# A change to a kernel

A Trainium2 kernel in Tile. Each change is traced through the code before it is run; then its result is given, and at the end why.

## The inputs

From the reference program:

~~~python
D_MODEL = 1024
BATCH = 1
SEQ = 512
DEPTH = 2
DEC_BATCH = 8
DEC_SEQ = 8
PAST_LEN = 4096
PAGE_SIZE = 128
D_RNN = D_MODEL
N_RNN_BLOCKS = 16
RNN_BLOCK = D_RNN // N_RNN_BLOCKS
CONV_A_WIDTH = 4
C_LRU = 8.0
D_SC = D_MODEL
CONV_B_WIDTH = 3
PROJ_COLS = D_RNN + 3 * D_SC + 2 * D_MODEL
N_KEYS = 128
N_EXPERTS = N_KEYS * N_KEYS
PEER_HEADS = 8
D_KEY = 256
D_KEY_HALF = D_KEY // 2
TOPK = 16
PEER_BLOCK = 128
EPS = 1e-6
kernel_name = "hybrid_rglru_shortconv_peer_step"
_drawn_inputs = setup_inputs
def setup_inputs(seed: int = 0) -> dict:
    key = jax.random.key(seed)
    ks = jax.random.split(key, 32)
    D = D_MODEL
    f32 = jnp.float32
    def nrm(k, shape, s):
        return jax.random.normal(k, shape, f32) * s
    a0 = jax.random.uniform(ks[18], (DEPTH, D_RNN), f32, 0.9, 0.999)
    a_base = a0 ** (1.0 / C_LRU)
    rg_lambda = jnp.log(a_base) - jnp.log1p(-a_base)
    return {
        'x_prompt': nrm(ks[0], (BATCH, SEQ, D), 1.0),
        'x_sample': nrm(ks[1], (DEC_BATCH, DEC_SEQ, D), 1.0),
        'c_prompt': nrm(ks[2], (BATCH, D), 1.0),
        'c_sample': nrm(ks[3], (DEC_BATCH, D), 1.0),
        'state_conv_a': nrm(ks[4], (DEPTH, DEC_BATCH, CONV_A_WIDTH - 1, D_RNN), 1.0),
        'state_h': nrm(ks[5], (DEPTH, DEC_BATCH, D_RNN), 0.5),
        'state_conv_b': nrm(ks[6], (DEPTH, DEC_BATCH, CONV_B_WIDTH - 1, D_SC), 1.0),
        'w_ada': nrm(ks[7], (DEPTH, D, 6 * D), 0.5 * D ** -0.5),
        'b_ada': nrm(ks[8], (DEPTH, 6 * D), 0.02),
        'norm1': 1.0 + nrm(ks[9], (DEPTH, D), 0.02),
        'norm2': 1.0 + nrm(ks[10], (DEPTH, D), 0.02),
        'w_in': nrm(ks[11], (DEPTH, D, PROJ_COLS), D ** -0.5),
        'conv_a_w': nrm(ks[12], (DEPTH, CONV_A_WIDTH, D_RNN), CONV_A_WIDTH ** -0.5),
        'conv_a_b': nrm(ks[13], (DEPTH, D_RNN), 0.02),
        'rg_w_a': nrm(ks[14], (DEPTH, N_RNN_BLOCKS, RNN_BLOCK, RNN_BLOCK), RNN_BLOCK ** -0.5),
        'rg_b_a': nrm(ks[15], (DEPTH, D_RNN), 0.02),
        'rg_w_x': nrm(ks[16], (DEPTH, N_RNN_BLOCKS, RNN_BLOCK, RNN_BLOCK), RNN_BLOCK ** -0.5),
        'rg_b_x': nrm(ks[17], (DEPTH, D_RNN), 0.02),
        'rg_lambda': rg_lambda,
        'conv_b_w': nrm(ks[19], (DEPTH, CONV_B_WIDTH, D_SC), CONV_B_WIDTH ** -0.5),
        'w_out': nrm(ks[20], (DEPTH, D, D), D ** -0.5),
        'peer_w_q': nrm(ks[21], (DEPTH, D, PEER_HEADS * D_KEY), D ** -0.5),
        'peer_sub_keys': nrm(ks[22], (DEPTH, PEER_HEADS, 2, N_KEYS, D_KEY_HALF), D_KEY_HALF ** -0.5),
        'peer_u': nrm(ks[23], (DEPTH, N_EXPERTS, D), D ** -0.5),
        'peer_v': nrm(ks[24], (DEPTH, N_EXPERTS, D), 0.5 * PEER_HEADS ** -0.5),
        'final_norm': 1.0 + nrm(ks[25], (D,), 0.02),
    }
def setup_inputs(seed=0):
    import zlib
    import numpy as np
    out = dict(_drawn_inputs(seed))
    spreads = {}
    factors = {'norm2': 5.873, 'rg_b_a': 8.0, 'rg_b_x': 6.534, 'final_norm': 2.788}
    for name, (base, spread) in spreads.items():
        noise = np.random.default_rng([zlib.crc32(name.encode()), seed]).standard_normal(out[name].shape)
        drawn = base * np.exp(spread * noise) if base else spread * noise
        out[name] = __import__('jax').numpy.asarray(drawn.astype(out[name].dtype))
    for name, factor in factors.items():
        out[name] = (out[name] * factor).astype(out[name].dtype)
    return out
~~~

## The kernel

This version passes the check below. Parts that the changes do not touch are left out, as marked.

~~~python
import collections
from contextlib import ExitStack
import numpy as np
import concourse.bass as bass
import concourse.tile as tile
from concourse import mybir
from concourse.masks import make_identity
from concourse._compat import with_exitstack
F32 = mybir.dt.float32
F32R = mybir.dt.float32r
BF16 = mybir.dt.bfloat16
F16 = mybir.dt.float16
I32 = mybir.dt.int32
U32 = mybir.dt.uint32
AF = mybir.ActivationFunctionType
ALU = mybir.AluOpType
AX = mybir.AxisListType
P = 128
L = 2
D = 1024
KT = D // P
NP = 512
SB, ST = 8, 8
NS = SB * ST
T = NP + NS
HA = 256
PARTS = [(0, HA), (HA, NP)]
NSEQ = 1 + SB
NEXP = 16384
TD = 384
NT = TD // P
NG = (NP - TD) // 64
NA = 64
NS_ = NA - 16
GI = 8
NCH = TD // 16
EPS = 1e-6
NEG = -3.0e38
GS = 16384.0
LEN = [16 // (a + 1) for a in range(16)]
OFF = [sum(LEN[:a]) for a in range(16)]
NC = sum(LEN)
ROWSETS = [(0, 1), (1, 2), (2, 3), (3, 4), (4, 5), (5, 8), (8, 16)]
AHEAD = 2000
NB = 4
NOW = 0
TROW = 1
PACE = 0.8
NAT = 18
ONPE = (0, 256)
SQ = 4
X1, X2, X3 = 2, 3, 5
EARLY = 20000
BOTH = 5
UAHEAD = 1
RAWS, HIS = 6, 4
ROWS = 5
XTS = 3
WORK = 9
SIDE = (2.5, 3.0)
MPUMP, QRATE, ARATE, BPUMP = 2.5, 0.0, 0.35, (2.9, 1.0)
O_BADA, O_N1, O_N2, O_CAB, O_RBA, O_RBX, O_LAM, O_CAW, O_CBW, NV = 0, 48, 56, 64, 72, 80, 88, 96, 128, 152
@with_exitstack
def hybrid_step(ctx: ExitStack, tc: tile.TileContext, xT, cT, wada, vecs, fnorm, win, wout, wq, swin, swout, swq, subk,
                rgwa, rgwx, bufa, h0, bufb, uT, utab, vtab, o_y, o_ca, o_h, o_cb):
    nc = tc.nc
    V, S, G, PE, SY = nc.vector, nc.scalar, nc.gpsimd, nc.tensor, nc.sync
    cp = ctx.enter_context(tc.tile_pool(name="cp", bufs=1))
    st = ctx.enter_context(tc.tile_pool(name="st", bufs=3))
    ps = ctx.enter_context(tc.tile_pool(name="ps", bufs=2, space=bass.MemoryType.PSUM))
    dr = ctx.enter_context(tc.tile_pool(name="dr", bufs=1, space=bass.MemoryType.DRAM))
    def bank(name):
        return ps.tile([P, 512], F32, tag="bank", bufs=4, name=name)
    def small(name):
        return ps.tile([P, 512], F32, tag="small", bufs=2, name=name)
    def ubank(name):
        return ps.tile([P, 512], F32, tag="u", bufs=2, name=name)
    x = cp.tile([P, KT, T], F32, name="x")
    ss = cp.tile([P, T], F32, name="ss")
    cs = st.tile([P, KT, NSEQ], F32, tag="rows", bufs=ROWS, name="cs")
    vall = cp.tile([P, L, NV], F32, name="vall")
    vts = [vall[:, l, :] for l in range(L)]
    with tc.high_priority(offset=EARLY):
        SY.dma_start(cs, cT)
        SY.dma_start(vall, vecs)
    ident = cp.tile([P, P], F32, name="ident")
    make_identity(nc, ident)
    eye2 = cp.tile([P, 64], F32, name="eye2")
    V.tensor_tensor(out=eye2, in0=ident[:, 0:64], in1=ident[:, 64:128], op=ALU.add)
    ones = cp.tile([P, P], F32, name="ones")
    G.memset(ones, 1.0 / D)
    eps = cp.tile([P, 1], F32, name="eps")
    G.memset(eps, EPS)
    iota2 = cp.tile([P, P, 2], F16, name="iota2")
    G.iota(iota2, pattern=[[1, P], [0, 2]], base=0, channel_multiplier=0, allow_small_or_imprecise_dtypes=True)
    io16 = cp.tile([P, 16], F16, name="io16")
    V.tensor_copy(io16, iota2[:, 0:16, 0])
    offs = cp.tile([P, 16], F16, name="offs")
    doff = cp.tile([P, 16], F16, name="doff")
    for a in range(16):
        G.memset(offs[:, a:a + 1], float(OFF[a]))
        G.memset(doff[:, a:a + 1], float(OFF[a] - OFF[a - 1]) if a else 0.0)
    c32 = cp.tile([P, KT, 32], F32, name="c32")
    G.memset(c32, 0.0)
    V.tensor_copy(c32[:, :, 0:NSEQ], cs)
    sel = cp.tile([P, NSEQ], F32, name="sel")
    V.tensor_tensor(out=sel, in0=ident[:, 0:NSEQ], in1=ident[:, 32:32 + NSEQ], op=ALU.add)
    for j in (64, 96):
        V.tensor_tensor(out=sel, in0=sel, in1=ident[:, j:j + NSEQ], op=ALU.add)
    def split_blk(raw, nm):
        hi = st.tile([P, D], F32R, tag="hi", bufs=HIS, name=f"hi_{nm}")
        lo = st.tile([P, D], F32R, tag="lo", bufs=HIS, name=f"lo_{nm}")
        with tc.high_priority(offset=AHEAD):
            S.activation(hi, raw, AF.Copy)
            anchor[0] = V.tensor_tensor(out=lo, in0=raw, in1=hi.bitcast(F32), op=ALU.subtract).ins
        return hi, lo
    def load_pair(src, nm, ahead=AHEAD):
        raw = [st.tile([P, D], F32, tag="raw", bufs=RAWS, name=f"raw{u}_{nm}") for u in range(2)]
        with tc.high_priority(offset=ahead):
            for u in range(2):
                SY.dma_start(raw[u], src[:, u, :])
        return raw
    def mm_tokens(out, hi, lo, xh, xl, parts=((0, NP),)):
        for c0, c1 in parts:
            for k in range(KT):
                w = slice(k * P, (k + 1) * P)
                for (a, b) in ((hi, xh), (hi, xl), (lo, xh)):
                    PE.matmul(out[:, c0:c1], a[:, w], b[:, k, c0:c1],
                              start=(k == 0 and a is hi and b is xh), stop=(k == KT - 1 and a is lo))
    gtasks = collections.deque()
    credit = [0.0]
    anchor = [None]
    def pump(n):
        credit[0] += n
        while credit[0] >= 1.0 and gtasks:
            with tc.issue_after(anchor[0]):
                gtasks.popleft()()
            credit[0] -= 1.0
        credit[0] = min(credit[0], 1.0)
    mods = {}
    late = []
    def ada(l, chunks, pool=None):
        if l not in mods:
            mods[l] = cp.tile([P, 48, NSEQ], F32, tag="mod", bufs=2, name=f"mod{l}")
        for ch in chunks:
            if pool and ch >= 3:
                both = pool.tile([P, 2, D], F32, tag="both", bufs=BOTH, name=f"both{l}_{ch}")
                with tc.high_priority(offset=EARLY):
                    SY.dma_start(both, wada[l, ch])
                raw = [both[:, 0, :], both[:, 1, :]]
            else:
                raw = load_pair(wada[l, ch], f"ada{l}_{ch}", EARLY if pool else AHEAD)
            pm = small(f"pm{l}_{ch}")
            for k in range(KT):
                j = k % 4
                PE.matmul(pm[j * 32:(j + 1) * 32, 0:256], c32[:, k, :], raw[k // 4][:, j * 256:(j + 1) * 256],
                          start=(k < 4), stop=(k >= 4))
            if pool:
                S.activation(first[:, ch * 256:(ch + 1) * 256], pm[:, 0:256], AF.Copy)
                continue
            ms = st.tile([P, 256], F32, tag="rows", bufs=ROWS, name=f"ms{l}_{ch}")
            S.activation(ms, pm[:, 0:256], AF.Copy)
            settle()
            late.append(lambda l=l, ch=ch, ms=ms: bring(l, ch, 1, ms))
    def bring(l, ch, n, ms):
        pt = small(f"pt{l}_{ch}")
        for q in range(2 * n):
            PE.matmul(pt[:, q * 16:q * 16 + NSEQ], ms[:, q * P:(q + 1) * P], sel, start=True, stop=True)
        V.tensor_tensor(out=mods[l][:, 2 * ch:2 * (ch + n), :],
                        in0=pt[:, 0:32 * n].rearrange("p (q s) -> p q s", s=16)[:, :, 0:NSEQ],
                        in1=vts[l][:, O_BADA + 2 * ch:O_BADA + 2 * (ch + n)].unsqueeze(2)
                        .to_broadcast([P, 2 * n, NSEQ]), op=ALU.add)
    def settle():
        while late:
            late.pop()()
    def squares(pool, tag, k, c0, c1, nm):
        if k == 0:
            S.activation(ss[:, c0:c1], x[:, k, c0:c1], AF.Square)
        else:
            sq = pool.tile([P, T], F32, tag=tag[0], bufs=tag[1], name=f"sq{nm}_{k}_{c0}")
            S.activation(sq[:, c0:c1], x[:, k, c0:c1], AF.Square)
            V.tensor_tensor(out=ss[:, c0:c1], in0=ss[:, c0:c1], in1=sq[:, c0:c1], op=ALU.add)
    def all_squares(c0, n, sq):
        S.activation(sq[:, :, 0:n], x[:, :, c0:c0 + n], AF.Square)
        if c0 not in ONPE:
            V.tensor_reduce(out=ss[:, c0:c0 + n], in_=sq[:, :, 0:n].rearrange("p k t -> p t k"), axis=AX.X, op=ALU.add)
            sq = None
        sums[c0] = (n, sq)
    sums = {}
    def rstd(c0, c1, nm):
        parts = sorted(s for s in sums if c0 <= s < c1)
        pv = (ubank if parts else small)(f"pv{nm}_{c0}")
        for s0 in parts:
            n, sq = sums.pop(s0)
            for k in range(KT if sq is not None else 1):
                PE.matmul(pv[:, s0 - c0:s0 - c0 + n], ones, sq[:, k, 0:n] if sq is not None else ss[:, s0:s0 + n],
                          start=(k == 0), stop=(sq is None or k == KT - 1))
        if not parts:
            PE.matmul(pv[:, 0:c1 - c0], ones, ss[:, c0:c1], start=True, stop=True)
        S.activation(ss[:, c0:c1], pv[:, 0:c1 - c0], AF.Sqrt, bias=eps[:, 0:1])
        V.reciprocal(ss[:, c0:c1], ss[:, c0:c1])
    def scales(pool, mod, nrm, part, nm):
        A = pool.tile([P, KT, NSEQ], F32, tag="A", bufs=1, name=f"A{nm}")
        V.scalar_tensor_tensor(out=A, in0=mod[:, (part + 1) * KT:(part + 2) * KT, :], scalar=1.0,
                               in1=nrm.unsqueeze(2).to_broadcast([P, KT, NSEQ]), op0=ALU.add, op1=ALU.mult)
        return A, mod[:, part * KT:(part + 1) * KT, :]
    def norm_mod(A, B, nm, put, ready=False):
        for c0, c1 in PARTS:
            if c0 == HA:
                settle()
            if not ready:
                rstd(c0, c1, nm)
            for k in range(KT):
                tmp = st.tile([P, NP], F32, tag="rows", bufs=ROWS, name=f"nt{nm}_{k}_{c0}")
                V.scalar_tensor_tensor(out=tmp[:, c0:c1], in0=x[:, k, c0:c1], scalar=A[:, k, 0:1], in1=ss[:, c0:c1],
                                       op0=ALU.mult, op1=ALU.mult)
                put(k, tmp, c0, c1, B[:, k, 0:1])
    def per_seq(v):
        return v.unsqueeze(3).to_broadcast([P, KT, SB, ST])
    def norm_samples(out, A, B):
        out4 = by_step(out)
        V.tensor_tensor(out=out, in0=x[:, :, NP:T], in1=ss[:, NP:T].unsqueeze(1).to_broadcast([P, KT, NS]), op=ALU.mult)
        V.tensor_tensor(out=out4, in0=out4, in1=per_seq(A[:, :, 1:NSEQ]), op=ALU.mult)
        V.tensor_tensor(out=out4, in0=out4, in1=per_seq(B[:, :, 1:NSEQ]), op=ALU.add)
    def by_step(v):
        return v.rearrange("p k (b t) -> p k b t", b=SB)
    def split_shift(hi, lo, tmp, shift):
        S.activation(hi, tmp, AF.Identity, bias=shift)
        V.scalar_tensor_tensor(out=lo, in0=tmp, scalar=shift, in1=hi.bitcast(F32), op0=ALU.add, op1=ALU.subtract)
    def split_whole(hi, lo, src):
        S.activation(hi, src, AF.Copy)
        V.tensor_tensor(out=lo, in0=src, in1=hi.bitcast(F32), op=ALU.subtract)
    def decay_rates():
        lam = vall[:, :, O_LAM:O_LAM + KT]
        cc, cn, chf, e, z, z2 = (cp.tile([P, L, KT], F32, name=n) for n in ("cc", "cn", "chf", "e", "z", "z2"))
# ... lines 236 to 251 left out
    def mixer(l, vt, mod):
        with tc.tile_pool(name=f"hn{l}", bufs=1) as hn, tc.tile_pool(name=f"mg{l}", bufs=1) as mg:
            hnh, hnl = (hn.tile([P, KT, NP], F32R, tag=n, bufs=1, name=f"{n}{l}") for n in ("hnh", "hnl"))
            mgf = mg.tile([P, KT, NP], F32, name="mgf")
            with tc.tile_pool(name=f"mx{l}", bufs=1) as mx:
                mixer_in(l, vt, mod, mx, hnh, hnl, mgf)
            mgh, mgl = (hn.tile([P, KT, NP], F32R, tag=t, bufs=1, name=f"{n}{l}")
# ... lines 259 to 262 left out
            for pr in range(KT // 2):
                raw = load_pair(wout[l, pr], f"wo{l}_{pr}")
                ks = (2 * pr, 2 * pr + 1)
                hl = [split_blk(raw[u], f"wo{l}_{ks[u]}") for u in range(2)]
                for c0, c1 in PARTS if pr == KT // 2 - 1 else ((0, NP),):
                    for u, k in enumerate(ks):
                        po = bank(f"po{l}_{k}_{c0}")
                        mm_tokens(po, *hl[u], mgh, mgl, ((c0, c1),))
# ... lines 271 to 273 left out
    def mixer_in(l, vt, mod, mx, hnh, hnl, mgf):
        rgs = [[mx.tile([P, P], F32, name=f"rg{l}_{n}_{m}") for m in range(2)] for n in range(4)]
        ba = mx.tile([P, KT, SB, 3], F32, name="ba")
        hz = mx.tile([P, KT, SB], F32, name="hz")
        bb = mx.tile([P, KT, SB, 2], F32, name="bb")
        ca_o = mx.tile([P, KT, NSEQ, 3], F32, name="ca_o")
        h_o = mx.tile([P, KT, NSEQ], F32, name="h_o")
        cb_o = mx.tile([P, KT, NSEQ, 2], F32, name="cb_o")
        xp = mx.tile([P, NP + 3], F32, name="xp")
        up = mx.tile([P, NP + 2], F32, name="up")
        cn, chf = (d[:, l, :] for d in decay)
        A, B = scales(mx, mod, vt[:, O_N1:O_N1 + KT], 0, f"a{l}")
# ... lines 286 to 296 left out
        def work(nm, shape=(NP,)):
            return mx.tile([P, *shape], F32, tag="w", bufs=WORK, name=f"{nm}{l}")
        def load_rg(c, pair):
            for t_, d_ in zip(pair, (rgwa, rgwx)):
                for h in range(2):
                    SY.dma_start(t_[h * 64:(h + 1) * 64, h * 64:(h + 1) * 64], d_[l, h][:, c, :])
        chain = samples(l, vt, mod, mx, A, B, work, load_rg, rgs[2:], (ba, hz, bb), (ca_o, h_o, cb_o))
        steps = [0.0]
        def beside():
            if todo:
                n = todo.pop(0)
                ada(n // 24, [n % 24])
            steps[0] += SIDE[l]
            while steps[0] >= 1.0:
                steps[0] -= 1.0
                if next(chain, None) is None:
                    steps[0] = -1e9
            if steps[0] < -1.0:
                pump(MPUMP)
        todo = list(range(8, 48 - NB)) if l == 0 else []
        for c in range(KT):
            blks = []
            rga, rgx = rgs[c % 2]
            load_rg(c, rgs[c % 2])
            def proj(g):
                if g % 2 == 0:
                    raw = load_pair(win[l, 3 * c + g // 2], f"wi{l}_{c}_{g}")
                    blks.extend([raw[0], raw[1]])
                hi, lo = split_blk(blks[g], f"wi{l}_{c}_{g}")
                o = bank(f"pj{l}_{c}_{g}")
                mm_tokens(o, hi, lo, hnh, hnl, PARTS if c == 0 and g < 2 else ((0, NP),))
                beside()
                return o
            def v(off, n=1):
                return vt[:, off + c * n:off + (c + 1) * n]
            pa = proj(0)
            S.activation(xp[:, 3:3 + NP], pa, AF.Copy)
            S.activation(ca_o[:, c, 0, :], xp[:, NP:NP + 3], AF.Copy)
            xc = work(f"xc{c}_")
# ... lines 336 to 345 left out
            for (o, w, b) in ((r, rga, O_RBA), (gi, rgx, O_RBX)):
                pg = (small if o is r else ubank)(f"pg{l}_{c}_{b}")
                PE.matmul(pg, w, xc, start=True, stop=True)
                S.activation(o, pg, AF.Sigmoid, bias=v(b))
            pgb = proj(2)
            sgb = work(f"sgb{c}_")
# ... lines 352 to 364 left out
            V.tensor_tensor(out=sga, in0=sga, in1=h, op=ALU.mult)
            pc = proj(3)
            cg = work(f"cg{c}_")
            S.activation(cg, pc, AF.Copy)
            pxs = proj(4)
            V.tensor_tensor(out=up[:, 2:2 + NP], in0=cg, in1=pxs, op=ALU.mult)
# ... lines 371 to 381 left out
        for _ in chain:
            pass
        settle()
        SY.dma_start(o_ca[l], ca_o)
        SY.dma_start(o_h[l], h_o)
        SY.dma_start(o_cb[l], cb_o)
    def samples(l, vt, mod, mx, A1, B1, work, load_rg, rgs, state, new):
# ... lines 389 to 392 left out
        def product(src, lhs, nm, put):
# ... lines 394 to 402 left out
            tm = st.tile([P, 512], F32, tag="rows", bufs=ROWS, name=f"tm{l}_{nm}")
# ... lines 404 to 409 left out
        def halves(v):
            return v.rearrange("p (r q) t -> p r q t", r=2)
        def given(pt):
            return pt.rearrange("p (q r t) -> p r q t", q=4, r=2)
        def evict(out, func):
            return lambda pt: S.activation(halves(out), given(pt), func)
        def over(v):
            return v.unsqueeze(2).to_broadcast([P, KT, NS])
        def taps(out, src, off, n):
            out4 = by_step(out)
            w = vt[:, off:off + KT * n].rearrange("p (k w) -> p k w", w=n)
            tmp = work(f"tap{off}_", grid)
            for j in range(n):
                o = out4 if j == 0 else by_step(tmp)
                V.tensor_tensor(out=o, in0=src[:, :, :, j:j + ST],
                                in1=w[:, :, j:j + 1].unsqueeze(3).to_broadcast([P, KT, SB, ST]), op=ALU.mult)
                if j:
                    V.tensor_tensor(out=out, in0=out, in1=tmp, op=ALU.add)
# ... lines 428 to 432 left out
        xs = mx.tile([P, KT, SB, ST + 3], F32, tag="sx", bufs=1, name=f"xs{l}")
        V.tensor_copy(xs[:, :, :, 0:3], ba)
        def put_xa(pt):
            for r in range(2):
                S.activation(xs[:, 4 * r:4 * r + 4, :, 3:3 + ST],
                             given(pt)[:, r].rearrange("p q (b t) -> p q b t", b=SB), AF.Copy)
# ... lines 439 to 450 left out
        for o, pg, b in ((r, pgs[0], O_RBA), (gi, pgs[1], O_RBX)):
# ... lines 452 to 457 left out
        S.activation(r, r, AF.Tanh, scale=-0.5)
# ... lines 459 to 462 left out
        ah = mx.tile([P, KT, SB], F32, name="ah")
# ... lines 464 to 477 left out
        us = mx.tile([P, KT, SB, ST + 2], F32, tag="sx", bufs=1, name=f"us{l}")
        V.tensor_copy(us[:, :, :, 0:2], bb)
        cg = work("scg", grid)
        yield from product(swin[l, 3], hs, "cg", evict(cg, AF.Copy))
        def put_u(pt):
            for r_ in range(2):
                q = slice(4 * r_, 4 * r_ + 4)
                V.tensor_tensor(out=us[:, q, :, 2:2 + ST], in0=by_step(cg)[:, q],
                                in1=given(pt)[:, r_].rearrange("p q (b t) -> p q b t", b=SB), op=ALU.mult)
# ... lines 487 to 505 left out
        xt = st.tile([P, D], F32, tag="xt", bufs=XTS, name=f"xts{l}")
        token_rows(xt, h2, f"s{l}")
        sv, si = mx.tile([P, 8, 16], F32, name="svs"), mx.tile([P, 8, 16], U32, name="sis")
        for j in range(2):
            qt = work(f"sqt{j}_")
            yield from product(swq[l, j], h2, f"wq{j}", lambda pt: S.activation(qt, pt, AF.Copy))
            sk = st.tile([P, 4, 2, P], F32, tag="rows", bufs=ROWS, name=f"sks{l}_{j}")
# ... lines 513 to 525 left out
        gidx, gate, dot = (cp.tile([P, 1, 4, 16], t, tag=n, bufs=1, name=f"{n}{l}")
                           for n, t in (("gidxs", I32), ("gates", F32), ("dots", F32)))
        ii, jj = (mx.tile([P, 4, 16], F32, name=n) for n in ("iis", "jjs"))
        flat = "p h k -> p (h k)"
        combine(mx, sv.rearrange("p (h a) k -> p h a k", a=2), si.rearrange("p (h a) k -> p h a k", a=2), 4, f"s{l}",
                gate[:, 0], ii.rearrange(flat), jj.rearrange(flat), lambda us_: None, wide_pool=st)
        V.scalar_tensor_tensor(out=jj, in0=ii, scalar=float(P), in1=jj, op0=ALU.mult, op1=ALU.add)
        V.tensor_scalar(out=gidx[:, 0], in0=jj, scalar1=float(l * NEXP), scalar2=None, op0=ALU.add)
        work_of = Gathered(f"s{l}", gidx, gate, dot, {0: xt})
        work_of.first(0, range(4))
        work_of.second(1, lambda g, acc: finish_samples(l, mod, acc))
        yield 1
    def finish_samples(l, mod, acc):
        pf = small(f"pfs{l}")
        for k in range(KT):
            PE.matmul(pf[:, k * 64:(k + 1) * 64], acc[:, k * P:(k + 1) * P], eye2, start=True, stop=True)
        tmp = st.tile([P, KT, SB, ST], F32, tag="rows", bufs=ROWS, name=f"fin{l}")
        V.tensor_tensor(out=tmp, in0=pf.rearrange("p (k b t) -> p k b t", k=KT, b=SB),
                        in1=per_seq(mod[:, 5 * KT:6 * KT, 1:NSEQ]), op=ALU.mult)
        V.tensor_tensor(out=x[:, :, NP:T], in0=x[:, :, NP:T], in1=tmp.rearrange("p k b t -> p k (b t)"), op=ALU.add)
        all_squares(NP, NS, st.tile([P, KT, P], F32, tag="rows", bufs=ROWS, name=f"sqs{l}"))
    def token_rows(xt, src, nm):
        for q in range(2):
            pt = small(f"pxt{nm}_{q}")
            for kk in range(4):
                k = 4 * q + kk
                for h in (0, 64):
                    PE.matmul(pt[h:h + 64, kk * P:(kk + 1) * P], src[:, k, :], ident, start=True, stop=True)
            S.activation(xt[:, q * 512:(q + 1) * 512], pt, AF.Copy)
    class Gathered:
        def __init__(self, nm, gidx, gate, dot, xt):
            self.nm, self.gidx, self.gate, self.dot, self.xt, self.acc = nm, gidx, gate, dot, xt, {}
        def rows_of(self, tab, nm, g, h, k):
            rt = st.tile([P, D], F32, tag="rows", bufs=ROWS, name=f"{nm}{self.nm}_{g}_{h}_{k}")
            G.indirect_dma_start(out=rt, out_offset=None, in_=tab,
                                 in_offset=bass.IndirectOffsetOnAxis(ap=self.gidx[:, g, h, k:k + 1], axis=0))
            return rt
        def udot(self, g, h, k):
            ur = self.rows_of(utab, "ur", g, h, k)
            V.tensor_tensor_reduce(out=ur, in0=ur, in1=self.xt[g], scale=1.0, scalar=0.0, op0=ALU.mult, op1=ALU.add,
                                   accum_out=self.dot[:, g, h, k:k + 1])
        def weigh(self):
            flat = "p g h k -> p (g h k)"
            S.activation(self.dot, self.dot, AF.Gelu)
            V.tensor_tensor(out=self.dot.rearrange(flat), in0=self.dot.rearrange(flat), in1=self.gate.rearrange(flat),
                            op=ALU.mult)
        def vsum(self, g, h, k):
            vr = self.rows_of(vtab, "vr", g, h, k)
            w = self.dot[:, g, h, k:k + 1]
            if h == 0 and k == 0:
                self.acc[g] = st.tile([P, D], F32, tag="xt", bufs=XTS, name=f"acc{self.nm}_{g}")
                V.tensor_scalar(out=self.acc[g], in0=vr, scalar1=w, scalar2=None, op0=ALU.mult)
            else:
                V.scalar_tensor_tensor(out=self.acc[g], in0=vr, scalar=w, in1=self.acc[g], op0=ALU.mult, op1=ALU.add)
        def first(self, g, heads):
            gtasks.extend([lambda h=h, k=k: self.udot(g, h, k) for h in heads for k in range(16)])
        def second(self, n, finish):
            gtasks.append(self.weigh)
            for g in range(n):
                gtasks.extend([lambda g=g, h=h, k=k: self.vsum(g, h, k) for h in range(4) for k in range(16)])
                gtasks.append(lambda g=g: finish(g, self.acc[g]))
    def peer(l, vt, mod):
        g2 = mod[:, 5 * KT:6 * KT, :]
        gd = [dr.tile([P, P, 16], F32, name=f"gd{l}_{n}") for n in range(NCH)]
        ad = [dr.tile([P, 2, TD], F32, name=f"ad{l}_{n}") for n in range(NS_ // 2)]
        with tc.tile_pool(name=f"pg{l}", bufs=1) as pg:
            h2h = pg.tile([P, NT + 1, KT, P], F32R, name="h2h")
            h2l = pg.tile([P, NT + 1, KT, P], F32R, name="h2l")
            gidx, gate, dot = (cp.tile([P, NG, 4, 16], t, tag=n, bufs=1, name=f"{n}{l}")
                               for n, t in (("gidx", I32), ("gate", F32), ("dot", F32)))
            work_of = Gathered(f"p{l}", gidx, gate, dot, {})
            def u_mm(i, hi, lo):
                pu = (ubank if i < NA else small)(f"pu{l}_{i}")
                for k in range(KT):
                    w = slice(k * P, (k + 1) * P)
                    for (a, b) in ((hi, h2h), (hi, h2l), (lo, h2h)):
                        PE.matmul(pu[:, 0:TD], a[:, w], b[:, 0:NT, k, :],
                                  start=(k == 0 and a is hi and b is h2h), stop=(k == KT - 1 and a is lo))
                return pu
            def finish(g, acc):
                pf = small(f"pf{l}_{g}")
                for k in range(KT):
                    PE.matmul(pf[:, k * 64:(k + 1) * 64], acc[:, k * P:(k + 1) * P], eye2, start=True, stop=True)
                c0 = TD + 64 * g
                for k in range(KT):
                    V.scalar_tensor_tensor(out=x[:, k, c0:c0 + 64], in0=pf[:, k * 64:(k + 1) * 64],
                                           scalar=g2[:, k, 0:1], in1=x[:, k, c0:c0 + 64], op0=ALU.mult, op1=ALU.add)
            sl = [pg.tile([P, 4, P], F16, name=f"sl{l}_{t}") for t in range(NT)]
            with tc.tile_pool(name=f"pa{l}", bufs=1) as pa:
                svd = [pa.tile([P, 16, 16], F32, name=f"svd{t}") for t in range(NT)]
                sid = [pa.tile([P, 16, 16], U32, name=f"sid{t}") for t in range(NT)]
                with tc.tile_pool(name=f"pq{l}", bufs=1) as pq:
                    queries(l, vt, mod, pq, h2h, h2l, svd, sid, work_of)
                work_of.second(NG, finish)
                with tc.tile_pool(name=f"pk{l}", bufs=1) as pk:
                    dense_slots(l, pk, svd, sid, sl)
            with tc.tile_pool(name=f"pc{l}", bufs=1) as pc:
                with tc.tile_pool(name=f"pr{l}", bufs=1) as pr:
                    res = phase_a(l, pg, pc, pr, sl, gd, ad, u_mm)
                with tc.tile_pool(name=f"pb{l}", bufs=1) as pb:
                    phase_b(l, pg, pc, pb, g2, gd, ad, res, u_mm, h2h, h2l)
    def topk_half(pool, sv, si, sc, nm, tick):
        V.max(out=sv[:, 0:8], in_=sc)
        V.max_index(out=si[:, 0:8], in_max=sv[:, 0:8], in_values=sc)
        s2 = pool.tile([P, P], F32, tag="s2", bufs=2, name=f"s2{nm}")
        V.match_replace(out=s2, in_to_replace=sv[:, 0:8], in_values=sc, imm_value=NEG)
        V.max(out=sv[:, 8:16], in_=s2)
        V.max_index(out=si[:, 8:16], in_max=sv[:, 8:16], in_values=s2)
        tick(1.0)
    def combine(pool, sv4, si4, nh, nm, gate, ii, jj, tick, gscale=None, bufs=1, wide_pool=None):
        n = nh * 16
        cand = pool.tile([P, nh, NC], F32, tag="cand", bufs=bufs, name=f"cand{nm}")
# ... lines 638 to 643 left out
        fv = pool.tile([P, nh, 16], F32, tag="fv", bufs=bufs, name=f"fv{nm}")
        fi = pool.tile([P, nh, 16], U32, tag="fi", bufs=bufs, name=f"fi{nm}")
        for h in range(nh):
            V.max(out=fv[:, h, 0:8], in_=cand[:, h, :])
            V.max_index(out=fi[:, h, 0:8], in_max=fv[:, h, 0:8], in_values=cand[:, h, :])
            c2 = pool.tile([P, NC], F32, tag="c2", bufs=2, name=f"c2{nm}_{h}")
# ... lines 650 to 653 left out
        ex = pool.tile([P, nh, 16], F32, tag="ex", bufs=bufs, name=f"ex{nm}")
        sm = pool.tile([P, nh], F32, tag="sm", bufs=bufs, name=f"sm{nm}")
        V.tensor_tensor(out=ex, in0=fv, in1=fv[:, :, 0:1].to_broadcast([P, nh, 16]), op=ALU.subtract)
        S.activation(ex, ex, AF.Exp)
        sif = pool.tile([P, nh, 2, 16], F16, tag="sif", bufs=bufs, name=f"sif{nm}")
        V.tensor_copy(sif, si4)
        dsi = pool.tile([P, nh, 16], F16, tag="dsi", bufs=bufs, name=f"dsi{nm}")
        V.tensor_copy(dsi[:, :, 0:1], sif[:, :, 0, 0:1])
        V.tensor_tensor(out=dsi[:, :, 1:16], in0=sif[:, :, 0, 1:16], in1=sif[:, :, 0, 0:15], op=ALU.subtract)
        pf = pool.tile([P, n], F16, tag="pf", bufs=bufs, name=f"pf{nm}")
        V.tensor_copy(pf, fi.rearrange("p h k -> p (h k)"))
        if wide_pool is None:
            eqpr = pool.tile([P, 2, n, 16], F16, tag="wide", bufs=bufs, name=f"eq{nm}")
        else:
            eqpr = wide_pool.tile([P, 2, n, 16], F16, tag="rows", bufs=ROWS, name=f"eq{nm}")
        eq, pr = eqpr[:, 0], eqpr[:, 1]
        t8 = pool.tile([P, n, 8], F16, tag="half", bufs=bufs, name=f"t8{nm}")
        bo = pool.tile([P, n], F16, tag="bo", bufs=bufs, name=f"bo{nm}")
        def rows(out):
            V.tensor_tensor(out=t8, in0=pr[:, :, 0:8], in1=pr[:, :, 8:16], op=ALU.add)
            V.tensor_tensor(out=t8[:, :, 0:4], in0=t8[:, :, 0:4], in1=t8[:, :, 4:8], op=ALU.add)
            V.tensor_tensor(out=t8[:, :, 0:2], in0=t8[:, :, 0:2], in1=t8[:, :, 2:4], op=ALU.add)
            V.tensor_tensor(out=out.unsqueeze(2), in0=t8[:, :, 0:1], in1=t8[:, :, 1:2], op=ALU.add)
            tick(0.2 * nh)
# ... lines 678 to 686 left out
        V.tensor_tensor(out=pr4, in0=eq4, in1=dsi.unsqueeze(2).to_broadcast(heads), op=ALU.mult)
        rows(ii)
        V.tensor_tensor(out=eq, in0=bo.unsqueeze(2).to_broadcast(wide), in1=io16.unsqueeze(1).to_broadcast(wide),
                        op=ALU.is_equal)
        V.tensor_tensor(out=pr4, in0=eq4, in1=sif[:, :, 1, :].unsqueeze(2).to_broadcast(heads), op=ALU.mult)
        tick(0.4 * nh)
        rows(jj)
        V.tensor_reduce(out=sm, in_=ex, axis=AX.X, op=ALU.add)
        V.reciprocal(sm, sm)
        if gscale is not None:
            V.tensor_scalar(out=sm, in0=sm, scalar1=gscale, scalar2=None, op0=ALU.mult)
        V.tensor_tensor(out=gate, in0=ex, in1=sm.unsqueeze(2).to_broadcast([P, nh, 16]), op=ALU.mult)
    def queries(l, vt, mod, pq, h2h, h2l, svd, sid, work_of):
        keep = pq.tile([P, KT, NP - TD], F32, name="keep")
        svg = pq.tile([P, NG, 8, 16], F32, name="svg")
        sig = pq.tile([P, NG, 8, 16], U32, name="sig")
        def tick(us):
            pump(QRATE * us)
        def put(k, tmp, c0, c1, shift):
            ts, src = slice(c0 // P, c1 // P), tmp[:, c0:c1].rearrange("p (a t) -> p a t", t=P)
            split_shift(h2h[:, ts, k, :], h2l[:, ts, k, :], src, shift)
            if c1 > TD:
                S.activation(keep[:, k, :], tmp[:, TD:NP], AF.Identity, bias=shift)
        norm_mod(*scales(pq, mod, vt[:, O_N2:O_N2 + KT], 3, f"b{l}"), f"b{l}", put)
        if l == 0:
            ada(1, range(24 - NB, 24))
            settle()
        for m in range(8):
            raw = load_pair(wq[l, m], f"wq{l}_{m}")
            sk = pq.tile([P, 2, P], F32, tag="sk", bufs=2, name=f"sk{l}_{m}")
            SY.dma_start(sk, subk[l, m])
            sg = pq.tile([P, NG * P], F32, tag="sg", bufs=2, name=f"sg{l}_{m}")
            sd = pq.tile([P, 2, TD], F32, tag="sd", bufs=2, name=f"sd{l}_{m}")
            qts = []
            for u in range(2):
                hp = m + 8 * u
                hi, lo = split_blk(raw[u], f"wq{l}_{hp}")
                pqs = bank(f"pq{l}_{hp}")
                for t0, t1 in ((0, 2), (2, 4)) if m == 0 else ((0, 4),):
                    for k in range(KT):
                        w = slice(k * P, (k + 1) * P)
                        for (a, b) in ((hi, h2h), (hi, h2l), (lo, h2h)):
                            PE.matmul(pqs[:, t0 * P:t1 * P], a[:, w], b[:, t0:t1, k, :],
                                      start=(k == 0 and a is hi and b is h2h), stop=(k == KT - 1 and a is lo))
                qt = pq.tile([P, NP], F32, tag="qt", bufs=2, name=f"qt{l}_{hp}")
                S.activation(qt, pqs, AF.Copy)
                qts.append(qt)
                if u:
                    pgs = small(f"pgs{l}_{m}")
                    for g in range(NG):
                        for w in range(2):
                            PE.matmul(pgs[w * 64:(w + 1) * 64, g * P:(g + 1) * P],
                                      qts[w][:, TD + 64 * g:TD + 64 * g + 64], sk[:, w, :], start=True, stop=True)
                    S.activation(sg, pgs[:, 0:NG * P], AF.Copy)
                pd = small(f"pd{l}_{hp}")
                for t in range(NT):
                    PE.matmul(pd[:, t * P:(t + 1) * P], qt[:, t * P:(t + 1) * P], sk[:, u, :], start=True, stop=True)
                S.activation(sd[:, u, :], pd[:, 0:TD], AF.Copy)
            for g in range(NG):
                topk_half(pq, svg[:, g, m, :], sig[:, g, m, :], sg[:, g * P:(g + 1) * P], f"g{l}_{m}_{g}", tick)
            if m == TROW:
                for g in range(NG):
                    work_of.xt[g] = st.tile([P, D], F32, tag="xt", bufs=XTS, name=f"xt{l}_{g}")
                    token_rows(work_of.xt[g], keep[:, :, g * 64:(g + 1) * 64], f"{l}_{g}")
            if m % 2:
                h = m // 2
                ii = pq.tile([P, NG, 16], F32, tag="ii", bufs=1, name=f"iig{l}_{h}")
                jj = pq.tile([P, NG, 16], F32, tag="jj", bufs=1, name=f"jjg{l}_{h}")
                combine(pq, svg[:, :, m - 1:m + 1, :], sig[:, :, m - 1:m + 1, :], NG, f"g{l}_{h}",
                        work_of.gate[:, :, h, :], ii.rearrange("p g k -> p (g k)"), jj.rearrange("p g k -> p (g k)"),
                        tick)
                V.scalar_tensor_tensor(out=jj, in0=ii, scalar=float(P), in1=jj, op0=ALU.mult, op1=ALU.add)
                V.tensor_scalar(out=work_of.gidx[:, :, h, :], in0=jj, scalar1=float(l * NEXP), scalar2=None, op0=ALU.add)
                for g in range(NG):
                    work_of.first(g, (h,))
            for u in range(2):
                for t in range(NT):
                    topk_half(pq, svd[t][:, m + 8 * u, :], sid[t][:, m + 8 * u, :], sd[:, u, t * P:(t + 1) * P],
                              f"d{l}_{m}_{u}_{t}", tick)
    def dense_slots(l, pk, svd, sid, sl):
        for t in range(NT):
            ii, jj, gg, gl = (pk.tile([P, P], F32, tag=n, bufs=2, name=f"{n}d{l}_{t}") for n in ("ii", "jj", "gg", "gl"))
            gh = pk.tile([P, P], F16, tag="gh", bufs=2, name=f"ghd{l}_{t}")
            combine(pk, svd[t].rearrange("p (h a) k -> p h a k", a=2), sid[t].rearrange("p (h a) k -> p h a k", a=2),
                    8, f"d{l}_{t}", gg.rearrange("p (h k) -> p h k", h=8), ii, jj, lambda us: pump(ARATE * us),
                    gscale=GS, bufs=2)
            V.tensor_copy(gh, gg)
            V.tensor_tensor(out=gl, in0=gg, in1=gh, op=ALU.subtract)
            V.tensor_tensor(out=gg, in0=gg, in1=gl, op=ALU.subtract)
            pt = small(f"ptd{l}_{t}")
            for n, s_ in enumerate((ii, jj, gg, gl)):
                PE.transpose(pt[:, n * P:(n + 1) * P], s_, ident)
            S.activation(sl[t].rearrange("p a b -> p (a b)"), pt, AF.Copy)
    def phase_a(l, pg, pc, pa, sl, gd, ad, u_mm):
        def tick(us):
            pump(ARATE * us)
        def slot(t, a, c0):
            return sl[t][:, a, c0:c0 + 4].rearrange("p (g n) -> p g n", n=2).unsqueeze(2).to_broadcast([P, 2, P, 2])
        def gate_piece(t, ch):
            n = t * 8 + ch
            pool, tag = (pc, "at") if n % 2 and n < NAT else (pa, "stg")
            stg = pool.tile([P, P, 16], F32, tag=tag, bufs=2, name=f"stg{l}_{t}_{ch}")
            for q in range(4):
                c0 = ch * 16 + q * 4
                oh = []
                for a in range(2):
                    o = pa.tile([P, 2, P, 2], F16, tag=f"oh{a}", bufs=1 + a, name=f"oh{a}{l}_{t}_{c0}")
# ... lines 794 to 796 left out
                A = pa.tile([P, 2, 2, P, 2], F16, tag="A", bufs=2, name=f"A{l}_{t}_{c0}")
# ... lines 798 to 801 left out
                for n in range(4):
                    for z in range(2):
                        PE.matmul(pgm[:, n * P:(n + 1) * P], oh[1][:, n // 2, :, n % 2], A[:, z, n // 2, :, n % 2],
                                  start=(z == 0), stop=(z == 1))
                S.activation(stg[:, :, 4 * q:4 * q + 4].rearrange("p i t -> p t i"),
                             pgm.rearrange("p (t i) -> p t i", i=P), AF.Copy, scale=1.0 / GS)
            S.dma_start(gd[t * 8 + ch], stg)
        tasks = []
        for t in range(NT):
            tasks += [(9.0, lambda t=t, ch=ch: gate_piece(t, ch)) for ch in range(8)]
        total = sum(c for c, _ in tasks)
        ti, done = 0, 0.0
        res = {}
        for pr in range(NA // 2):
            raw = load_pair(uT[l, pr], f"u{l}_{pr}")
            i0 = 2 * pr // GI * GI
            if 2 * pr < NS_:
                ao = pg.tile([P, 2, TD], F32, tag="ao", bufs=2, name=f"ao{l}_{pr}")
            else:
                if i0 not in res:
                    res[i0] = pc.tile([P, GI, TD], F32, tag="at", bufs=2, name=f"at{l}_{i0}")
                ao = res[i0][:, 2 * pr - i0:2 * pr - i0 + 2, :]
            for u in range(2):
                i = 2 * pr + u
                hi, lo = split_blk(raw[u], f"u{l}_{i}")
                pu = u_mm(i, hi, lo)
                S.activation(ao[:, u, :], pu[:, 0:TD], AF.Gelu)
            if 2 * pr < NS_:
                S.dma_start(ad[pr], ao)
            while ti < len(tasks) and done <= total * (pr + 1) / (NA // 2 * PACE):
                done += tasks[ti][0]
                with tc.high_priority(offset=NOW):
                    tasks[ti][1]()
                ti += 1
        while ti < len(tasks):
            with tc.high_priority(offset=NOW):
                tasks[ti][1]()
            ti += 1
        return res
    def phase_b(l, pg, pc, pb, g2, gd, ad, res, u_mm, h2h, h2l):
        pv = []
        for t in range(NT):
            pv.append([(bank if t < 2 else ubank)(f"pvo{l}_{t}_{q}") for q in range(2)])
        wht, wlt = (h_[:, NT, :, :].rearrange("p k t -> p (k t)") for h_ in (h2h, h2l))
        order = list(range(NA, P, GI)) + list(range(NS_, NA, GI)) + list(range(0, NS_, GI))
        def meet(pair):
            i0, pr = pair
            uraw = load_pair(uT[l, i0 // 2 + pr], f"ub{l}_{i0}_{pr}")
            ao = pg.tile([P, 2, TD], F32, tag="ao", bufs=2, name=f"ao{l}_{i0 + 2 * pr}")
            for u in range(2):
                i = i0 + 2 * pr + u
                hi, lo = split_blk(uraw[u], f"ub{l}_{i}")
                pu = u_mm(i, hi, lo)
                S.activation(ao[:, u, :], pu[:, 0:TD], AF.Gelu)
            return ao
        def products(t, n, wh, wl, vh, vl):
            tk = slice(t * P, (t + 1) * P)
            for (a, b) in ((wh, vh), (wh, vl), (wl, vh)):
                for q in range(2):
                    PE.matmul(pv[t][q], a[:, tk], b[:, q * 512:(q + 1) * 512],
                              start=(n == 0 and a is wh and b is vh), stop=(n == P - 1 and a is wl))
        pairs = [(i0, pr) for i0 in order for pr in range(GI // 2)]
        acts = {}
        gt = at = None
        for n, (i0, pr) in enumerate(pairs):
            for p_ in pairs[n:n + 1 + UAHEAD]:
                if p_[0] >= NA and p_ not in acts:
                    acts[p_] = meet(p_)
            if n == P // 2 - SQ:
                S.activation(pb.tile([P, 1], F32, name="spare"), eps, AF.Sqrt)
            if pr == 0:
                gt = pb.tile([P, NCH, GI, 16], F32, tag="gt", bufs=2, name=f"gt{l}_{i0}")
                for c in range(NCH):
                    SY.dma_start(gt[:, c], gd[c][:, i0:i0 + GI, :])
                at = res.get(i0)
                if i0 < NS_:
                    at = pc.tile([P, GI, TD], F32, tag="at", bufs=2, name=f"at{l}_{i0}")
                    for c in range(GI // 2):
                        SY.dma_start(at[:, 2 * c:2 * c + 2, :], ad[i0 // 2 + c])
            vraw = load_pair(vtab[l * NEXP + (i0 + 2 * pr) * P:l * NEXP + (i0 + 2 * pr + 2) * P, :]
                             .rearrange("(a j) d -> j a d", a=2), f"v{l}_{i0}_{pr}")
            for u in range(2):
                i = i0 + 2 * pr + u
                w = acts[(i0, pr)][:, u, :] if at is None else at[:, i - i0, :]
                vh, vl = split_blk(vraw[u], f"v{l}_{i}")
                wh, wl = (w_[:, u * TD:(u + 1) * TD] for w_ in (wht, wlt))
                V.tensor_tensor(out=w.rearrange("p (n t) -> p n t", t=16), in0=w.rearrange("p (n t) -> p n t", t=16),
                                in1=gt[:, :, i - i0, :], op=ALU.mult)
                S.activation(wh, w, AF.Copy)
                V.tensor_tensor(out=wl, in0=w, in1=wh.bitcast(F32), op=ALU.subtract)
                for t in range(NT):
                    products(t, 2 * n + u, wh, wl, vh, vl)
                pump(BPUMP[i0 < NA])
        for _ in range(1000):
            pump(1)
        ys, sq = (pb.tile([P, NT, KT, P], F32, tag="gt", bufs=2, name=f"{n_}{l}") for n_ in ("ys", "sq"))
        all_squares(TD, P, sq[:, 1])
        for t in range(NT):
            yt = ys[:, t].rearrange("p k t -> p (k t)")
            for q in range(2):
                S.activation(yt[:, q * 512:(q + 1) * 512], pv[t][q], AF.Copy)
            cols = slice(t * P, (t + 1) * P)
            for q in range(2):
                pt = small(f"pyt{l}_{t}_{q}")
                for kk in range(4):
                    k = 4 * q + kk
# ... lines 908 to 914 left out
    for l in range(L):
        vt = vts[l]
        if l == 0:
            with tc.tile_pool(name="ia", bufs=1) as ia:
                first = ia.tile([P, D * 2], F32, name="first")
# ... lines 920 to 934 left out
    with tc.tile_pool(name="fp", bufs=1) as fp:
        fn = fp.tile([P, KT], F32, name="fn")
        SY.dma_start(fn, fnorm)
        y = fp.tile([P, KT, T], F32, name="y")
# ... lines 939 to 945 left out
def _chan(a):
    a = np.moveaxis(a, -1, 0)
    a = a.reshape((KT, P) + a.shape[1:])
    return np.swapaxes(a, 0, 1)
# ... lines 950 to 957 left out
    def pm(v, lead=()):
        return v.reshape(L, -1, P).transpose(0, 2, 1)
# ... lines 960 to 978 left out
    def state(a):
        return f(np.stack([_chan(a[l]) for l in range(L)], 0))
# ... lines 981 to 986 left out
_OUTS = [(P, KT, T), (L, P, KT, NSEQ, 3), (L, P, KT, NSEQ), (L, P, KT, NSEQ, 2)]
def kernel(**inputs):
# ... lines 989 to 992 left out
    for name, a in _layout(inputs).items():
        arrays[f"in_{name}_dram"] = a
        args.append(nc.dram_tensor(f"in_{name}_dram", a.shape, mybir.dt.from_np(a.dtype), kind="ExternalInput").ap())
    for n, shape in enumerate(_OUTS):
        args.append(nc.dram_tensor(f"out_{n}_dram", shape, F32, kind="ExternalOutput").ap())
# ... lines 998 to 1009 left out
~~~

## The check

Each version is built for the chip and then run in the instruction-level simulator with its race detector on. The run must end, and the outputs must be finite and agree with the reference within bounds. A version can fail by a data race, a semaphore race, a deadlock, NaN or inf, wrong values, a read of memory that it has not written, or a refusal by the build. The simulator fills memory that was never written with NaN and refuses most reads of bytes that still belong to an earlier tile. Tile gives a tile its slot at its first write; tiles of one tag take their slots in the order in which the code first writes them, while other ready work may be reordered; a deadlock over slots is found when the kernel is built.

## Change 1, to the kernel above

~~~diff
--- before.py
+++ after.py
@@ -30,7 +30,7 @@
 TD = 384
 NT = TD // P
 NG = (NP - TD) // 64
-NA = 64
+NA = 72
 NS_ = NA - 16
 GI = 8
 NCH = TD // 16
@@ -42,9 +42,9 @@
 NC = sum(LEN)
 ROWSETS = [(0, 1), (1, 2), (2, 3), (3, 4), (4, 5), (5, 8), (8, 16)]
 AHEAD = 2000
-NB = 4
 NOW = 0
 TROW = 1
+TIES = (14, 18, 22)
 PACE = 0.8
 NAT = 18
 ONPE = (0, 256)
@@ -57,8 +57,8 @@
 ROWS = 5
 XTS = 3
 WORK = 9
-SIDE = (2.5, 3.0)
-MPUMP, QRATE, ARATE, BPUMP = 2.5, 0.0, 0.35, (2.9, 1.0)
+SIDE = (3.0, 3.5)
+MPUMP, QRATE, ARATE, BPUMP = 2.5, 0.0, 0.3, (3.0, 1.0)
 O_BADA, O_N1, O_N2, O_CAB, O_RBA, O_RBX, O_LAM, O_CAW, O_CBW, NV = 0, 48, 56, 64, 72, 80, 88, 96, 128, 152
 @with_exitstack
 def hybrid_step(ctx: ExitStack, tc: tile.TileContext, xT, cT, wada, vecs, fnorm, win, wout, wq, swin, swout, swq, subk,
@@ -304,8 +304,7 @@
         steps = [0.0]
         def beside():
             if todo:
-                n = todo.pop(0)
-                ada(n // 24, [n % 24])
+                ada(l, [todo.pop(0)])
             steps[0] += SIDE[l]
             while steps[0] >= 1.0:
                 steps[0] -= 1.0
@@ -313,7 +312,7 @@
                     steps[0] = -1e9
             if steps[0] < -1.0:
                 pump(MPUMP)
-        todo = list(range(8, 48 - NB)) if l == 0 else []
+        todo = list(range(8, 24)) if l == 0 else []
         for c in range(KT):
             blks = []
             rga, rgx = rgs[c % 2]
@@ -594,14 +593,27 @@
             gidx, gate, dot = (cp.tile([P, NG, 4, 16], t, tag=n, bufs=1, name=f"{n}{l}")
                                for n, t in (("gidx", I32), ("gate", F32), ("dot", F32)))
             work_of = Gathered(f"p{l}", gidx, gate, dot, {})
+            ends = {}
             def u_mm(i, hi, lo):
                 pu = (ubank if i < NA else small)(f"pu{l}_{i}")
                 for k in range(KT):
                     w = slice(k * P, (k + 1) * P)
                     for (a, b) in ((hi, h2h), (hi, h2l), (lo, h2h)):
-                        PE.matmul(pu[:, 0:TD], a[:, w], b[:, 0:NT, k, :],
-                                  start=(k == 0 and a is hi and b is h2h), stop=(k == KT - 1 and a is lo))
+                        ends[i] = PE.matmul(pu[:, 0:TD], a[:, w], b[:, 0:NT, k, :],
+                                            start=(k == 0 and a is hi and b is h2h),
+                                            stop=(k == KT - 1 and a is lo)).ins
                 return pu
+            def activations(pr, ao):
+                raw = load_pair(uT[l, pr], f"u{l}_{pr}")
+                for u in range(2):
+                    i = 2 * pr + u
+                    hi, lo = split_blk(raw[u], f"u{l}_{i}")
+                    pu = u_mm(i, hi, lo)
+                    S.activation(ao[:, u, :], pu[:, 0:TD], AF.Gelu)
+            def spilled(pr):
+                ao = pg.tile([P, 2, TD], F32, tag="ao", bufs=2, name=f"ao{l}_{pr}")
+                activations(pr, ao)
+                S.dma_start(ad[pr], ao)
             def finish(g, acc):
                 pf = small(f"pf{l}_{g}")
                 for k in range(KT):
@@ -618,10 +630,12 @@
                     queries(l, vt, mod, pq, h2h, h2l, svd, sid, work_of)
                 work_of.second(NG, finish)
                 with tc.tile_pool(name=f"pk{l}", bufs=1) as pk:
-                    dense_slots(l, pk, svd, sid, sl)
+                    for pr in range(TIES[-1] // 2 + 1):
+                        spilled(pr)
+                    dense_slots(l, pk, svd, sid, sl, ends)
             with tc.tile_pool(name=f"pc{l}", bufs=1) as pc:
                 with tc.tile_pool(name=f"pr{l}", bufs=1) as pr:
-                    res = phase_a(l, pg, pc, pr, sl, gd, ad, u_mm)
+                    res = phase_a(l, pg, pc, pr, sl, gd, activations, spilled)
                 with tc.tile_pool(name=f"pb{l}", bufs=1) as pb:
                     phase_b(l, pg, pc, pb, g2, gd, ad, res, u_mm, h2h, h2l)
     def topk_half(pool, sv, si, sc, nm, tick):
@@ -708,9 +722,7 @@
             if c1 > TD:
                 S.activation(keep[:, k, :], tmp[:, TD:NP], AF.Identity, bias=shift)
         norm_mod(*scales(pq, mod, vt[:, O_N2:O_N2 + KT], 3, f"b{l}"), f"b{l}", put)
-        if l == 0:
-            ada(1, range(24 - NB, 24))
-            settle()
+        settle()
         for m in range(8):
             raw = load_pair(wq[l, m], f"wq{l}_{m}")
             sk = pq.tile([P, 2, P], F32, tag="sk", bufs=2, name=f"sk{l}_{m}")
@@ -763,7 +775,7 @@
                 for t in range(NT):
                     topk_half(pq, svd[t][:, m + 8 * u, :], sid[t][:, m + 8 * u, :], sd[:, u, t * P:(t + 1) * P],
                               f"d{l}_{m}_{u}_{t}", tick)
-    def dense_slots(l, pk, svd, sid, sl):
+    def dense_slots(l, pk, svd, sid, sl, ends):
         for t in range(NT):
             ii, jj, gg, gl = (pk.tile([P, P], F32, tag=n, bufs=2, name=f"{n}d{l}_{t}") for n in ("ii", "jj", "gg", "gl"))
             gh = pk.tile([P, P], F16, tag="gh", bufs=2, name=f"ghd{l}_{t}")
@@ -774,10 +786,11 @@
             V.tensor_tensor(out=gl, in0=gg, in1=gh, op=ALU.subtract)
             V.tensor_tensor(out=gg, in0=gg, in1=gl, op=ALU.subtract)
             pt = small(f"ptd{l}_{t}")
-            for n, s_ in enumerate((ii, jj, gg, gl)):
-                PE.transpose(pt[:, n * P:(n + 1) * P], s_, ident)
+            with tc.issue_after(ends[TIES[t]]):
+                for n, s_ in enumerate((ii, jj, gg, gl)):
+                    PE.transpose(pt[:, n * P:(n + 1) * P], s_, ident)
             S.activation(sl[t].rearrange("p a b -> p (a b)"), pt, AF.Copy)
-    def phase_a(l, pg, pc, pa, sl, gd, ad, u_mm):
+    def phase_a(l, pg, pc, pa, sl, gd, activations, spilled):
         def tick(us):
             pump(ARATE * us)
         def slot(t, a, c0):
@@ -812,22 +825,17 @@
         total = sum(c for c, _ in tasks)
         ti, done = 0, 0.0
         res = {}
-        for pr in range(NA // 2):
-            raw = load_pair(uT[l, pr], f"u{l}_{pr}")
+        for pr in range(TIES[-1] // 2 + 1, NA // 2):
             i0 = 2 * pr // GI * GI
             if 2 * pr < NS_:
-                ao = pg.tile([P, 2, TD], F32, tag="ao", bufs=2, name=f"ao{l}_{pr}")
+                spilled(pr)
             else:
                 if i0 not in res:
                     res[i0] = pc.tile([P, GI, TD], F32, tag="at", bufs=2, name=f"at{l}_{i0}")
-                ao = res[i0][:, 2 * pr - i0:2 * pr - i0 + 2, :]
-            for u in range(2):
-                i = 2 * pr + u
-                hi, lo = split_blk(raw[u], f"u{l}_{i}")
-                pu = u_mm(i, hi, lo)
-                S.activation(ao[:, u, :], pu[:, 0:TD], AF.Gelu)
-            if 2 * pr < NS_:
-                S.dma_start(ad[pr], ao)
+                activations(pr, res[i0][:, 2 * pr - i0:2 * pr - i0 + 2, :])
+            if l + 1 < L and pr % 3:
+                with tc.high_priority(offset=AHEAD):
+                    ada(l + 1, range(pr - pr // 3 - 1, min(pr - pr // 3, 24)))
             while ti < len(tasks) and done <= total * (pr + 1) / (NA // 2 * PACE):
                 done += tasks[ti][0]
                 with tc.high_priority(offset=NOW):
@@ -837,6 +845,7 @@
             with tc.high_priority(offset=NOW):
                 tasks[ti][1]()
             ti += 1
+        settle()
         return res
     def phase_b(l, pg, pc, pb, g2, gd, ad, res, u_mm, h2h, h2l):
         pv = []
~~~

### Trace

1. The diff, hunk by hunk.
 - `NA` goes 64 to 72, so `NS_` goes 48 to 56. This moves the `u_mm` bank choice, the number of `ad` DRAM tiles, the keys of `res` and `order`.
 - `NB` is dropped and `TIES = (14, 18, 22)` is added.
 - `SIDE`, `ARATE` and `BPUMP` change pacing only.
 - `beside` calls `ada(l, [todo.pop(0)])`; `todo` becomes `range(8, 24)` for layer 0.
 - `u_mm` records `ends[i]`. `activations` and `spilled` are factored out (tags raw, hi, lo, u, ao).
 - `peer` runs `spilled(pr)` before `dense_slots`.
 - `queries` loses `ada(1, range(24 - NB, 24))` and keeps `settle()`.
 - `dense_slots` wraps its transposes in `issue_after`.
 - The `phase_a` loop starts at `TIES[-1] // 2 + 1`, calls `ada(l + 1, ...)` on some trips, and ends with `settle()`.

2. Do `u_mm` pairs cover all i once? `TIES[-1] // 2 + 1` = 12. `peer` runs `spilled` for pr = 0..11, giving i = 0..23. `phase_a` runs pr = 12..35, giving i = 24..71. `2 * pr < 56` holds to pr = 27, so `ad[0..27]` are all written; `ad` has `NS_ // 2` = 28 tiles. pr = 28..31 fill `res[56]` and 32..35 fill `res[64]`. Every index is covered.

3. Does phase_b agree? `order` is 72..120 (7 blocks), 56 and 64, then 0..48 (7 blocks): 16 in all. Blocks at or above `NA` go through `meet`, and `res.get` gives None for them, so `acts` serves. Blocks 56 and 64 come from `res`; the rest reload from `ad`. Consistent. In phase_b `pvo` holds all four bank slots and both u slots; `u_mm` with i >= 72 takes `small`, so no u slot is requested while held. That closes bank exhaustion.

4. Can the "at" slots deadlock? `stg` uses "at" for odd n < 18. The task pace is `done <= 216 * (pr + 1) / 28.8`. At pr = 12 the bound is 97.5, so 11 pieces are written. At pr = 27 it is 210, and `done` reaches 216, so all 24 are out before `res[56]` is first written at pr = 28. The two res tiles then take the two slots after the staging tiles. In phase_b the tile for i0 = 0 waits for `res[56]`, whose last reader precedes it in the code. No cycle appears.

5. Do `ends[14]`, `ends[18]` and `ends[22]` exist when read? They are set in the `spilled` loop, which is traced before `dense_slots` within the same `peer` call. Each transpose gains an edge to a TensorE instruction written earlier in the code, and that matmul depends on h2h, raw loads and the u slots, none of which needs `ptd`. So the edge cannot close a loop. `sl` still gets written from `pt` after all four transposes.

6. The new `spilled` calls in the pk scope: "ao" sits in `pg`, already open, at 2 x 3072 bytes as before. The ao tile is written by Gelu on both halves, then stored; the later load from `ad[pr]` follows by tracked DRAM dependence. Nothing there reads early.

7. Who now writes the modulation of layer 1? In the passing code `todo = range(8, 44)` gave n = 8..23 for layer 0 and n = 24..43 for layer 1 chunks 0..19, and `queries` added chunks 20..23. Now `todo` gives only layer 0 chunks 8..23, with six `beside` calls per c over 8 values of c, so 16 are consumed. Layer 1 rests wholly on phase_a of layer 0:
 `if l + 1 < L and pr % 3:` then `ada(l + 1, range(pr - pr // 3 - 1, min(pr - pr // 3, 24)))`.

8. Running that by hand.
 - pr = 12: 12 % 3 = 0, skipped.
 - pr = 13: 13 - 4 - 1 = 8, so chunk 8.
 - pr = 14: chunk 9. pr = 16: 16 - 5 - 1 = 10. pr = 17: 11.
 - Middle, pr = 25: 25 - 8 - 1 = 16.
 - Last, pr = 35: 35 - 11 - 1 = 23, so chunk 23.
 The trips cover chunks 8..23. Chunks 0..7 belong to pr = 1, 2, 4, 5, 7, 8, 10, 11. Those pairs are now run by `spilled(pr)` in `peer`, which calls `load_pair`, `split_blk`, `u_mm`, Gelu and a store, and no `ada`.

9. Could something else fill chunks 0..7 of layer 1? Printed `ada` calls are in `beside` with the current l (and `todo` is empty for l = 1) and in phase_a. The left-out lines 920 to 934 follow `if l == 0` and the `first` tile; they are unchanged, and the passing code already obtained all 24 chunks of layer 1 from the two printed places. The `if pool:` arm writes `first`, 2048 columns wide, enough for eight chunks only, matching layer 0 chunks 0..7. Nothing printed supplies layer 1's.

10. Which bytes are missing and who reads them? `bring` writes `mods[l][:, 2 * ch:2 * (ch + n), :]` with n = 1, so chunks 8..23 fill rows 16..47. Rows 0..15 of `mod1` are unwritten. Layer 1's mixer calls `scales(mx, mod, vt[:, O_N1:O_N1 + KT], 0, ...)`, which reads `mod[:, 8:16, :]` for A and returns `mod[:, 0:8, :]` as B. All 16 rows are missing. `mod1` is the second slot of tag "mod" in `cp`, a pool open for the whole kernel and used by only two tiles, so no earlier tile left values there; the bytes hold the simulator's NaN fill.

11. Does it spread? A multiplies x in `norm_mod`, making `tmp` NaN, then hnh and hnl, then every layer 1 projection. `norm_samples` does likewise for samples. The tile itself does have a writer (chunks 8..23), so its slot is given and the build has no unwritten tile to object to.

12. The other side of ada in phase_a: `pm` and `pt` take `small` slots, `ms` a "rows" slot in code order beside the gather tasks. Each predecessor's release depends only on code-earlier instructions, so this waits without closing a loop. The final `settle()` brings chunk 23.

13. Weighing: indices, slots and ties hold up. The certain fault on every schedule is rows 0..15 of `mod1` never being computed, and the first VectorE read in layer 1's `scales` picks up NaN fill. It could be labelled a read of unwritten memory, but the memory is NaN-filled rather than an earlier tile's, so the run is expected to stop on NaN. The forecast is a failure by NaN.

Verdict before the run: it produces NaN or inf (chance of passing: 3 in 100).

### Result

The version read memory that it had not written, or went out of bounds.

~~~text
RuntimeError: Attempt to read data for sbuf tensor mod1_7793 (id: 1177) accessed memory that's uninitialized
~~~

## Trying a fix

Steps 8 to 10 found this: `mod1_7793` is `mods[1]`, unwritten in rows 0..15 because chunks 0..7 lost their `ada`. The repair tried here supplies them beside the `spilled(pr)` calls in `peer`, where the eight skipped pairs went, and settles before `dense_slots` pumps gathers.

~~~diff
--- before.py
+++ after.py
@@ -633,4 +633,8 @@
                     for pr in range(TIES[-1] // 2 + 1):
                         spilled(pr)
+                        if l + 1 < L and pr % 3:
+                            with tc.high_priority(offset=AHEAD):
+                                ada(l + 1, range(pr - pr // 3 - 1, min(pr - pr // 3, 24)))
+                    settle()
                     dense_slots(l, pk, svd, sid, sl, ends)
             with tc.tile_pool(name=f"pc{l}", bufs=1) as pc:
~~~

Pairs 1, 2, 4, 5, 7, 8, 10 and 11 now give chunks 0..7, and `phase_a` still gives 8..23, so all 48 rows of `mod1` are written once. No tile tag or pool space is added. The `raw`, `small` and `rows` slots see eight more chunks; no `pump` stands among them, and `settle()` frees the last `ms` before the gathers. The remaining risk is a fault in layer 1 that the early stop hid. Chance of passing: 90 in 100.

The patched version passed the check.

The run confirms that the added calls fill the missing rows and that layer 1 then passes; the patched version was not run on a chip. It cures the fault and keeps every part of the change. The extra `settle()` places the `bring` of chunk 7 before `dense_slots` in the code; no run tested whether it is needed. The 24 trips of `phase_a`, 12 to 35, could instead each take one chunk.

## Why change 1 failed

The deciding rule is that every row must be written before it is read. It comes from the check, which refuses a read of memory that the version has not written, and the code shows the gap.

The earlier passing kernel has the same read, protected by `todo` reaching chunk 19 of layer 1 and by `ada(1, range(24 - NB, 24))`.

A chip would be harmed too: by the code, layer 1 would scale and shift with leftover SBUF bytes (not run).

The trace in hindsight. The trace found the right cause, but the predicted symptom was not the one reported. Step 8 decided it, with step 10 turning chunks into rows.

Step 13 is false where it says "the run is expected to stop on NaN". The check refused the read itself as uninitialized, before any NaN result was reported, so the spread in step 11 was never reported.

Step 7's "six `beside` calls per c" rests partly on left-out lines, since only `proj(0)`, `proj(2)`, `proj(3)` and `proj(4)` are printed. Step 9 also relies on the unseen lines of the layer loop; the message settles that they do not fill the whole gap. Step 12 is false where it says "Each predecessor's release depends only on code-earlier instructions". `ada` writes the new `ms` before its `settle()` calls `bring` for the previous one, so that earlier "rows" slot is held for a reader that comes later in the code. The pass of the patched version supports steps 2 to 6, and the conclusion of step 12 that no loop closes, in the simulator only.

To carry over. When a loop's start is raised because its early trips move to another function, list every side job tied to the loop index and recount what its formula yields over the new range, against every row that is read later.
